# A change to a kernel

A Trainium2 kernel in Tile. Each change is traced through the code before it is run; then its result is given, and at the end why.

## The inputs

From the reference program:

~~~python
D_MODEL = 1024
BATCH = 1
SEQ = 512
DEPTH = 2
S5_WIDTH = D_MODEL // 2
S5_GROUP = 16
S5_GROUPS = S5_WIDTH // S5_GROUP
S5_STATE = 64
DT_MIN = 1e-3
DT_MAX = 1e-1
SB_WIDTH = D_MODEL - S5_WIDTH
SB_HEAD_DIM = 64
SB_HEADS = SB_WIDTH // SB_HEAD_DIM
SB_BLOCK = 128
EVEN_IN = S5_WIDTH + 3 * SB_WIDTH
CONV_WIDTH = D_MODEL
CONV_SIZE = 31
FFN_HIDDEN = 4 * D_MODEL
N_EVEN = (DEPTH + 1) // 2
N_ODD = DEPTH // 2
DEEPNORM_ALPHA = (2 * DEPTH) ** 0.25
DEEPNORM_BETA = (8 * DEPTH) ** -0.25
LN_EPS = 1e-5
kernel_name = "s5_stickbreak_conformer_deepnorm_hybrid"
~~~

The reference program's inputs, by name, type and shape:

~~~text
x: float32 [1, 512, 1024]
ln1_g: float32 [2, 1024]
ln1_b: float32 [2, 1024]
ln2_g: float32 [2, 1024]
ln2_b: float32 [2, 1024]
ffn_w1: float32 [2, 1024, 4096]
ffn_b1: float32 [2, 4096]
ffn_w2: float32 [2, 4096, 1024]
ffn_b2: float32 [2, 1024]
mix_w_in: float32 [1, 1024, 2048]
mix_b_in: float32 [1, 2048]
s5_lambda_re: float32 [1, 32, 64]
s5_lambda_im: float32 [1, 32, 64]
s5_log_dt: float32 [1, 32]
s5_b_re: float32 [1, 32, 64, 16]
s5_b_im: float32 [1, 32, 64, 16]
s5_c_re: float32 [1, 32, 16, 64]
s5_c_im: float32 [1, 32, 16, 64]
s5_d: float32 [1, 512]
s5_w_glu: float32 [1, 512, 1024]
s5_b_glu: float32 [1, 1024]
mix_w_out: float32 [1, 1024, 1024]
mix_b_out: float32 [1, 1024]
conv_w_pw1: float32 [1, 1024, 2048]
conv_b_pw1: float32 [1, 2048]
conv_w_dw: float32 [1, 31, 1024]
conv_b_dw: float32 [1, 1024]
conv_ln_g: float32 [1, 1024]
conv_ln_b: float32 [1, 1024]
conv_w_pw2: float32 [1, 1024, 1024]
conv_b_pw2: float32 [1, 1024]
~~~

## The kernel

This version passes the check below. Parts that the changes do not touch are left out, as marked.

~~~python
import math
from contextlib import ExitStack
import concourse.bass as bass
import concourse.tile as tile
from concourse import mybir
from concourse.masks import make_identity
from concourse._compat import with_exitstack
F32 = mybir.dt.float32
F32R = mybir.dt.float32r
I32 = mybir.dt.int32
AF = mybir.ActivationFunctionType
ALU = mybir.AluOpType
PSUM = bass.MemoryType.PSUM
P = 128
T = 512
H = 256
D = 1024
KT = D // P
ALPHA = 4.0 ** 0.25
EPS = 1e-5
MAGIC = 12582912.0
LOG2E = 1.4426950408889634
LN2HI = 0.693359375
LN2LO = -2.12194440e-4
INV2PI = 0.15915494309189535
C1 = 6.28125
C2 = 0.0019350051879882812
C3 = 3.0199159819e-07
TWOPI = 6.2831850
GELU_C = 0.7978845608028654
GELU_A = 0.044715
CONV = 31
PE_TAPS = ((0, 0, 24, 0, 0, 24, 31, 31), (0, 0, 0, 0, 0, 0, 31, 31))
PARTS = (5, 4)
CONV_ORDER = "d2 g0 g1 v0 v0 g2 v0 v0 g3 p2 v1 c2 x0 v1 v1 v1 m2 f2 v0 g4 v1 v3 v3 g5 d5 v3 g6 p5 d7 d6 v3 c5 v3 m5 f5 g70 p6 v40 v40 c6 v40 m6 f6 v40 p70 c70 u71 m70 f70 M0 g71 v41 Q0 v41 p71 n0 n0 n0 n0 v41 t c71 v41 t m71 f71 t t M1 t Q1 n1 n1 n1 n1".split()
SPLIT_TILES = 1
FFN_BLOCKS = ((8, 8, 8, 8), (8, 8, 6, 4, 6))
LEAD = 6
TOGETHER = {'fl1': 2}
LN_ON_V = "abcd"
KEEP_FROM = 8
AHEAD = (5, 4)
FJ = 3
BEFORE = (1, 3, 1, 2)
MIX_BUFS = (3, 4, 1, 3, 3)
WARM = 24
QK_BUFS = (2, 2, 1, 1)
SP_BUFS = {"A": 1, "B": 2, "C": 2}
TABLES_FIRST = (0, 1, 2, 3)
ORDER = "q0 k0 v0 G0 s0 a0sB a0sC a0t q1 k1 y0 a0wB0 a0wC0 a0wC1 a0wB1 a0sA a0vC r G1 w0 s1 a0wA0 v1 a0wA1 a0vB a1sC a1sB y1 q2 a0vA a1wC0 a1wC1 e0 G2 a1sA s2 k2 a1wB0 a0e a1t v2 a1wB1 a1vC y2 a1vB e1 a1wA0 a2sB a1wA1 q3 a1vA a1e e2 G3 a2sC s3 k3 a2wB1 a2t a2wC0 a2wC1 a2vC a2sA a2wB0 R y3 e3 v3 a3sC a2wA0 a2vB a2wA1 a3sB l0 a2vA a2e a3wC0 a3wC1 l1 a3t a3sA a3wB1 l2 l3 a3wA0 a3vC a3wB0 a3wA1 o0 o1 o2 o3 o4 o5 a3vB a3vA a3e o6 o7".split()
class Weights:
    def __init__(self, tc, ahead):
        self.tc, self.nc, self.ahead = tc, tc.nc, ahead
        self.slots, self.units, self.raw, self.urgent, self.fence, self.hold = [], [], None, True, None, False
        self.done, self.got, self.chunk, self.ready, self.kept = 0, 0, {}, {}, {}
    def add_slots(self, pool, n):
        self.slots += [(pool, len(self.slots) + i) for i in range(n)]
    def fetch(self, i):
        key, src, nk, ncol, off, width = self.units[i]
        if key not in self.chunk:
            self.chunk[key] = self.raw.tile([P, nk, width], F32, tag="raw", name=f"raw{i}", bufs=2)
            self.nc.sync.dma_start(self.chunk[key], src)
    def prep_to(self, n):
        if self.urgent:
            with self.tc.high_priority():
                self._prep(n)
        else:
            self._prep(n)
    def _prep(self, n):
        nc = self.nc
        while self.done < min(n, len(self.units)):
            key, src, nk, ncol, off, width = self.units[self.done]
            if key[0] == "split":
                pool, s = self.slots[self.done % len(self.slots)]
                w = tuple(pool.tile([P, nk, ncol], F32R, tag=f"w{x}{s}", name=f"w{x}{self.done}", bufs=1) for x in ("hi", "lo"))
                for x, d in zip(w, self.kept[key[1]]):
                    nc.gpsimd.dma_start(x, d)
                self.ready[self.done] = w
                self.done += 1
                continue
            self.fetch(self.done)
            raw = self.chunk[key][:, :, off : off + ncol]
            pool, s = self.slots[self.done % len(self.slots)]
            hi = pool.tile([P, nk, ncol], F32R, tag=f"whi{s}", name=f"whi{self.done}", bufs=1)
            lo = pool.tile([P, nk, ncol], F32R, tag=f"wlo{s}", name=f"wlo{self.done}", bufs=1)
            if key[0] == "q":
                i0 = nc.scalar.mul(hi, raw, 0.125).ins
                i1 = nc.vector.scalar_tensor_tensor(lo, raw, 0.125, hi.bitcast(F32), op0=ALU.mult, op1=ALU.subtract).ins
            else:
                i0 = nc.scalar.copy(hi, raw).ins
                i1 = nc.vector.tensor_sub(lo, raw, hi.bitcast(F32)).ins
            if self.fence:
                self.tc.add_manual_dep(i0, self.fence[0], NOSYNC, reason="behind the layer norm")
                self.tc.add_manual_dep(i1, self.fence[1], NOSYNC, reason="behind the layer norm")
            self.ready[self.done] = (hi, lo)
            self.done += 1
    def keep(self, i):
        w = self.next()
        self.kept[i] = tuple(self.tc.dram_tile([P, *w[0].shape[1:]], F32, name=f"kept{x}{i}") for x in "hl")
        for x, d in zip(w, self.kept[i]):
            self.nc.sync.dma_start(d, x.bitcast(F32))
    def first(self):
        self._prep(1)
        self.got += 1
        return self.ready.pop(0)
    def next(self):
        self.prep_to(self.got + 1 + (0 if self.hold else self.ahead))
        r = self.ready.pop(self.got)
        self.got += 1
        return r
def units_of(name, w, k0, nk, cols, width):
    ncol = 1024 // nk
    out = []
    for c in cols:
        base = c // width * width
        src = w[k0 * P : (k0 + nk) * P, base : base + width].rearrange("(k p) n -> p k n", p=P)
        out.append(((name, k0, base), src, nk, ncol, c - base, width))
    return out
SET = {AF.Sin: "trig_and_small", AF.Exp: "natural_log_exp_and_others", AF.Ln: "natural_log_exp_and_others",
       AF.Tanh: "sigmoid_and_others", AF.Sigmoid: "sigmoid_and_others", AF.Silu: "silu_and_others",
       AF.Abs_reciprocal_sqrt: "abs_reciprocal_sqrt_and_small"}
NOSYNC = mybir.DependencyInfo(mybir.DependencyClass.NoSync, mybir.DependencyReason.DATA)
class Act:
    def __init__(self, tc):
        self.tc, self.nc, self.cur, self.load, self.run = tc, tc.nc, None, None, []
    def __call__(self, out, in_, func, **kw):
        want = SET.get(func)
        if want is None:
            return self.nc.scalar.activation(out, in_, func, **kw).ins
        if want != self.cur:
            load = self.nc.scalar.preload_act_table_set(want).ins
            for name in self.run:
                self.tc.add_manual_dep(load, name, NOSYNC, reason="table set")
            self.cur, self.load, self.run = want, load, []
        ins = self.nc.scalar.activation(out, in_, func, **kw).ins
        self.tc.add_manual_dep(ins, self.load.name, NOSYNC, reason="table set")
        self.run.append(ins.name)
@with_exitstack
def kernel_body(ctx: ExitStack, tc: tile.TileContext, a: dict, out: bass.AP):
    nc = tc.nc
    act = Act(tc)
    V, S, G, PE = nc.vector, nc.scalar, nc.gpsimd, nc.tensor
    cst = ctx.enter_context(tc.tile_pool(name="cst", bufs=1))
    pgp = ctx.enter_context(tc.tile_pool(name="pgp", bufs=1))
    def const(shape, name, dt=F32):
        return cst.tile(shape, dt, tag=name, name=name)
    def page(name, dt=F32R):
        return pgp.tile([P, T], dt, tag="pg", name=name, bufs=24)
    X = [const([P, T], f"X{j}") for j in range(KT)]
# ... lines 150 to 170 left out
    PV = const([P, nrow], "PV")
    bq8 = const([P, 4], "bq8")
    PB = const([P, 16], "PB")
    def pv(n, i):
        if n == "mix_b_in":
            return PB[:, i : i + 1]
        return PV[:, vrow[n] + i : vrow[n] + i + 1]
    def split(hi, lo, src):
        i0 = S.copy(hi, src).ins
        i1 = V.tensor_sub(lo, src, hi.bitcast(F32)).ins
        return i0.name, i1.name
    def gemm(ps, w, ksl, xs, c0, c1, start=True, stop=True):
        hi, lo = w
        n = len(xs)
        for k in range(n):
            xh, xl = xs[k]
            for i, (u, v) in enumerate(((hi, xh), (hi, xl), (lo, xh))):
                ins = PE.matmul(ps[:, c0:c1], u[:, k, ksl], v[:, c0:c1], start=start and k == 0 and i == 0,
                                stop=stop and k == n - 1 and i == 2).ins
        return ins
    wpool = ctx.enter_context(tc.tile_pool(name="mw", bufs=1))
    mix = ExitStack()
    mps = mix.enter_context(tc.tile_pool(name="mps", bufs=2, space=PSUM))
    att = mix.enter_context(tc.tile_pool(name="att", bufs=2))
    s5 = mix.enter_context(tc.tile_pool(name="s5", bufs=1))
# ... lines 196 to 206 left out
    def psum(tag, name, bufs):
        return mps.tile([P, T], F32, tag=tag, name=name, bufs=bufs)
    def mm(name):
        return psum("mm", name, MIX_BUFS[0])
    def zz(name):
        return psum("z", name, MIX_BUFS[1])
    def s5ps(name):
        return psum("z", name, MIX_BUFS[1])
    nat = s5.tile([96, P], F32, tag="nat", name="nat")
    V.memset(nat, 0.0)
    brow = s5.tile([16, P], F32, tag="brow", name="brow")
    S.dma_start(nat[0:16, :], a["s5_lambda_re"][0].rearrange("(r g) n -> r (g n)", g=2))
    S.dma_start(nat[16:32, :], a["s5_lambda_im"][0].rearrange("(r g) n -> r (g n)", g=2))
    nsm = s5.tile([96, 34], F32, tag="nsm", name="nsm")
# ... lines 221 to 225 left out
    W = Weights(tc, 2)
    W.add_slots(wpool, 3)
    W.raw, W.units = s5, units
# ... lines 229 to 231 left out
    with tc.high_priority():
        for j in range(KT):
            tag, bufs = (("spt", MIX_BUFS[3]), ("wt", MIX_BUFS[4]), ("q", QK_BUFS[0]), ("k", QK_BUFS[1]))[(0, 1, 0, 1, 0, 1, 3, 2)[j]]
            xt = att.tile([P, 4, P], F32, tag=tag, name=f"xin{j}", bufs=bufs)
            nc.sync.dma_start(xt, a["x"][0][:, P * j : P * (j + 1)].rearrange("(b p) f -> p b f", p=P))
            xin.append(xt)
    W.fetch(1)
    Braw = s5.tile([P, 2, 16, 16], F32, tag="Braw", name="Braw")
    Craw = [s5.tile([P, 4, P], F32, tag="sp", name=f"Craw{i}", bufs=6) for i in range(2)]
    for i, n in enumerate(("re", "im")):
        nc.sync.dma_start(Braw[:, i], a[f"s5_b_{n}"][0].rearrange("(r g) n q -> (g n) r q", g=2))
        csrc = a[f"s5_c_{n}"][0].rearrange("(i g) p n -> (g p) i n", i=4)
# ... lines 244 to 246 left out
    for i in range(WARM):
        ready = PE.transpose(warm[:, :P], ident, ident).ins
    xs, w0, u0 = [], None, mm("u0")
    def u0_part(k, after):
        xh, xl = xs[k]
        for i, (u, v) in enumerate(((w0[0], xh), (w0[0], xl), (w0[1], xh))):
            ins = PE.matmul(u0, u[:, k], v, start=k == 0 and i == 0, stop=k == KT - 1 and i == 2).ins
            tc.add_manual_dep(ins, after, NOSYNC, reason="order of the first products")
            after = ins.name
        return ins
    u0_last = ready
    for j in range(KT):
        ps = (mm if j % 2 else s5ps)(f"xT{j}")
        for b in range(4):
            ins = PE.transpose(ps[:, b * P : (b + 1) * P], xin[j][:, b, :], ident).ins
            if j == 0 or j > 2:
                tc.add_manual_dep(ins, u0_last.name, NOSYNC, reason="order of the first products")
        xh, xl = page(f"x0h{j}"), page(f"x0l{j}")
        with tc.high_priority():
            W.fence = split(xh, xl, ps)
            if j == 0:
                W.fence = None
                w0 = W.first()
        S.copy(X[j], ps)
        xs.append((xh, xl))
        if j > 1:
            u0_last = u0_part(j - 2, ins.name)
        if j == 2:
            parp = zz("parp")
            ins = PE.transpose(parp[:, :96], nat, ident[:96, :96]).ins
            tc.add_manual_dep(ins, u0_last.name, NOSYNC, reason="order of the first products")
            PE.transpose(parp[:, 96:112], brow, ident[:16, :16])
            par = s5.tile([P, 96], F32, tag="par", name="par")
            V.tensor_copy(par, parp[:, :96])
# ... lines 281 to 286 left out
    LR, LI, LDT, DD = par[:, 0:16], par[:, 16:32], par[:, 32:48], par[:, 64:80]
    cnt = [0]
    def small(w=16, dt=F32):
        cnt[0] += 1
        return s5.tile([P, w], dt, tag=f"sm{cnt[0]}", name=f"sm{cnt[0]}")
    def ts(o, x, s1, s2, op0, op1):
        V.tensor_scalar(o, x, s1, s2, op0=op0, op1=op1)
        return o
    def tt(o, x, y, op):
        V.tensor_tensor(o, x, y, op=op)
        return o
    def stt(o, x, s, y, op0, op1):
        V.scalar_tensor_tensor(o, x, s, y, op0=op0, op1=op1)
        return o
    def exps(x):
# ... lines 302 to 309 left out
        ki = ts(small(16, I32), k, 127.0, 8388608.0, ALU.add, ALU.mult)
        p2 = ki.bitcast(F32)
        e = stt(small(), s, 1.0, p2, ALU.add, ALU.mult)
        m = tt(small(), s, p2, ALU.mult)
        em1 = stt(small(), p2, -1.0, m, ALU.add, ALU.add)
        return e, em1
    ts(LR, LR, -1e-4, None, ALU.min, ALU.bypass)
# ... lines 317 to 330 left out
    mr = stt(small(), t1, -2.0, em1, ALU.mult, ALU.add)
    d2, t2 = small(), small()
    tt(d2, LR, LR, ALU.mult)
    tt(t2, LI, LI, ALU.mult)
    tt(d2, d2, t2, ALU.add)
    V.reciprocal(d2, d2)
    cr, ci = small(), small()
    tt(cr, mr, LR, ALU.mult)
    tt(t2, mi, LI, ALU.mult)
    tt(cr, cr, t2, ALU.add)
    tt(cr, cr, d2, ALU.mult)
    tt(ci, mi, LR, ALU.mult)
    tt(t2, mr, LI, ALU.mult)
    tt(ci, ci, t2, ALU.subtract)
    tt(ci, ci, d2, ALU.mult)
    PW = s5.tile([P, 2, 5, 16], F32, tag="PW", name="PW")
    V.memset(PW[:, 0, 0, :], 1.0)
# ... lines 348 to 350 left out
    def cmul(oR, oI, xR, xI, yR, yI, shape):
        m = [s5.tile(shape, F32, tag=f"cm{len(shape)}{i}", name="cm") for i in range(2)]
        tt(m[0], xR, yR, ALU.mult)
        tt(m[1], xI, yI, ALU.mult)
        oR(m[0], m[1])
        tt(m[0], xR, yI, ALU.mult)
        tt(m[1], xI, yR, ALU.mult)
        oI(m[0], m[1])
    def sub_to(o):
        return lambda x, y: tt(o, x, y, ALU.subtract)
    def add_to(o):
        return lambda x, y: tt(o, x, y, ALU.add)
# ... lines 363 to 366 left out
    EE = s5.tile([P, 2, 4, 16], F32, tag="EE", name="EE")
    crb, cib = cr.unsqueeze(1).broadcast_to([P, 4, 16]), ci.unsqueeze(1).broadcast_to([P, 4, 16])
    def rev(o, op):
        def f(x, y):
            for k in range(4):
                tt(o[:, 3 - k, :], x[:, k, :], y[:, k, :], op)
        return f
# ... lines 374 to 383 left out
    cii = s5.tile([P, P], I32, tag="cii", name="cii")
    G.iota(cii, pattern=[[1, P]], base=0, channel_multiplier=0)
    cix = s5.tile([P, P], F32, tag="cix", name="cix")
    V.tensor_copy(cix, cii)
    def q4(x, q):
        return x[:, 4 * q : 4 * q + 4]
    def spage(name, tag="sp", bufs=6):
        return s5.tile([P, 4, P], F32, tag=tag, name=name, bufs=bufs)
    tabs = []
    def tables(q):
# ... lines 394 to 406 left out
        act(tc_, fb, AF.Sin, bias=hpi_c, scale=-TWOPI)
        tabs.append((tc_, ts_))
    for q in TABLES_FIRST:
        tables(q)
    Gx = s5.tile([P, 2, 4, 4, 2, 16], F32, tag="Gx", name="Gx")
    Cx = s5.tile([P, 2, 4, 5, 2, 16], F32, tag="Cx", name="Cx")
    Tx = s5.tile([P, 4, P], F32, tag="Tx", name="Tx")
    Sx = s5.tile([P, 2, 4, P], F32, tag="Sx", name="Sx")
    for t_ in (Gx, Cx, Tx, Sx):
        G.memset(t_, 0.0)
    U = s5.tile([P, 16, P], F32, tag="U", name="U")
    vv = []
    def halves(o, op, neg=False):
        def f(x, y):
            for h in range(2):
                hp = slice(h * 64, h * 64 + 64)
                dst = o[hp, :, :, h, :]
                if neg:
                    stt(dst, x[hp], -1.0, y[hp], ALU.mult, op)
                else:
                    tt(dst, x[hp], y[hp], op)
        return f
    gts = {}
    def s5_tables(q):
# ... lines 431 to 439 left out
        for i in range(2):
            gp = mm(f"gp{q}{i}")
            for r in range(4):
                PE.transpose(gp[:, r * P : (r + 1) * P], Gx[:, i, r].rearrange("p t g q -> p (t g q)"), ident)
            g_ = spage(f"gt{q}{i}", f"gt{i}", 1)
            S.copy(g_, gp.rearrange("p (r c) -> p r c", r=4))
            gt.append(g_)
        gts[q] = gt
        tp = mm(f"tp{q}")
        for i in range(2):
            for r in range(4):
                PE.matmul(tp[32 * r : 32 * r + 32, :P], Gx[:, i, r, 3].rearrange("p g q -> p (g q)"),
                          Cx[:, i, r, 0:4].rearrange("p t g q -> p (t g q)"),
                          start=i == 0, stop=i == 1, tile_position=(0, 32 * r))
        tk = s5.tile([P, P], F32, tag=("cii", "cix")[q % 2], name=f"tk{q}")
# ... lines 455 to 458 left out
    def s5_states(q):
# ... lines 460 to 462 left out
        for r in range(4):
            PE.matmul(vR[:, r * P : (r + 1) * P], gt[0][:, r], U[:, 4 * q + r], start=True, stop=True)
        for r in range(4):
            PE.matmul(vI[:, r * P : (r + 1) * P], gt[1][:, r], U[:, 4 * q + r], start=True, stop=True)
        vRv, vIv = (x.rearrange("p (r c) -> p r c", r=4) for x in (vR, vI))
        m1, m2, m3, m4 = (spage(f"m{k}{q}") for k in range(4))
        tt(m1, vRv, co, ALU.mult)
        tt(m4, vRv, si, ALU.mult)
        tt(m2, vIv, si, ALU.mult)
        tt(m3, vIv, co, ALU.mult)
        tt(m1, m1, m2, ALU.add)
        tt(m3, m3, m4, ALU.subtract)
        dk = spage(f"dk{q}")
        G.affine_select(dk, q4(r4, q).unsqueeze(2).broadcast_to([P, 4, P]), pattern=[[0, 4], [1, P]],
                        compare_op=ALU.is_gt, fill=0.0, base=0, channel_multiplier=0)
        flat = lambda x: x.rearrange("p r c -> p (r c)")
        V.tensor_tensor_scan(flat(m2), flat(dk), flat(m1), 0.0, op0=ALU.mult, op1=ALU.add)
        V.tensor_tensor_scan(flat(m4), flat(dk), flat(m3), 0.0, op0=ALU.mult, op1=ALU.add)
        n1, n2 = spage(f"n1{q}"), spage(f"n2{q}")
        tt(m1, m2, co, ALU.mult)
        tt(n1, m4, si, ALU.mult)
        tt(m3, m4, co, ALU.mult)
        tt(n2, m2, si, ALU.mult)
        tt(Sx[:, 0, :, 1:], m1[:, :, : P - 1], n1[:, :, : P - 1], ALU.subtract)
        tt(Sx[:, 1, :, 1:], m3[:, :, : P - 1], n2[:, :, : P - 1], ALU.add)
    def s5_outputs(q):
        yp = mm(f"yp{q}")
        for r in range(4):
            o = yp[:, r * P : (r + 1) * P]
            PE.matmul(o, Tx[:, r], U[:, 4 * q + r], start=True, stop=False)
            for i in range(2):
                PE.matmul(o, Cx[:, i, r, 1:5].rearrange("p t g q -> p (t g q)"), Sx[:, i, r], start=False, stop=i == 1)
        for r in range(4):
            stt(U[:, 4 * q + r], U[:, 4 * q + r], DD[:, 4 * q + r : 4 * q + r + 1], yp[:, r * P : (r + 1) * P], ALU.mult, ALU.add)
        vv.append(U[:, 4 * q : 4 * q + 4])
    proj_last = []
    Cd = s5.tile([P, 2, 16, 16], F32, tag="Cd", name="Cd")
    def c_states(last):
        with tc.issue_after(last):
            for i in range(2):
                cp = zz(f"cp{i}")
                for b in range(4):
                    PE.transpose(cp[:, b * P : (b + 1) * P], Craw[i][:, b, :], ident)
                cv = cp.rearrange("p (r g q) -> p r g q", g=2, q=16)
                for h in range(2):
                    hp = slice(h * 64, h * 64 + 64)
                    V.tensor_copy(Cd[hp, i], cv[hp, :, h, :])
    def in_proj(tile_i, name):
        w = W.next()
        ps = mm(name)
        proj_last[:] = [gemm(ps, w, slice(0, P), xs, 0, T)]
        return ps, pv("mix_b_in", tile_i)
    Ud = [tc.dram_tile([P, T], F32, name=f"Ud{j}") for j in range(4)]
    for j in range(4):
# ... lines 517 to 519 left out
        up = att.tile([P, T], F32, tag="wt", name=f"ue{j}", bufs=MIX_BUFS[4])
# ... lines 521 to 525 left out
    def rows_to_columns():
        rows = s5.tile([P, 2, P], F32, tag="sp", name="rows", bufs=6)
        G.memset(rows, 0.0)
        for n in vecs:
            src = a[n].rearrange("a (r f) -> (a r) f", f=P)
            r0, m = vrow[n], a[n].shape[0] * a[n].shape[1] // P
            done = 0
            while done < m:
                half, at = divmod(r0 + done, P)
                c = min(m - done, P - at)
                nc.sync.dma_start(rows[at : at + c, half, :], src[done : done + c])
                done += c
        rows_part.append(rows)
    rows_part = []
    def columns():
        rows, pvp = rows_part[0], mm("pvp")
        for i in range(2):
            PE.transpose(pvp[:, i * P : (i + 1) * P], rows[:, i, :], ident)
        V.tensor_copy(PV, pvp[:, :nrow])
    def projected(n, p):
        s = "qkv".index(n)
        ps, b = in_proj(4 + 4 * s + p, f"{n}{p}")
        t_ = att.tile([P, T], F32, tag=n, name=f"{n}{p}", bufs=QK_BUFS[s])
        act(t_, ps, AF.Identity, bias=b if s else bq8[:, p : p + 1])
        return t_
    cat = [None] * KT
    def attention(p):
        made = {}
        def turned(_):
            vps = mm(f"vt{p}")
            v_ = hq[f"v{p}"]
            for b in range(4):
                PE.transpose(vps[:, b * P : (b + 1) * P], v_[:, b * P : (b + 1) * P], ident)
            vt = made["vt"] = att.tile([P, 4, P], F32, tag="vt", name=f"vt{p}", bufs=QK_BUFS[3])
            S.copy(vt, vps.rearrange("p (b c) -> p b c", b=4))
        groups = {}
        for h in range(2):
            groups[f"A{h}"] = ((h, 0, 0),)
            groups[f"B{h}"] = ((h, 1, 0), (h, 3, 384))
            groups[f"C{h}"] = ((h, 2, 0),)
        at = {(h, kb): (g, o) for g, bl in groups.items() for h, kb, o in bl}
        diag = {"A": slice(0, 1), "B": slice(0, 4, 3), "C": slice(0, 1)}
        zs, sps, ws_, summed = {}, {}, {}, [0, 0]
        def mask(x, g):
            x = x.rearrange("p (b c) -> p b c", c=P)[:, diag[g[0]], :]
            return G.affine_select(x, x, pattern=[[0, x.shape[1]], [1, P]], compare_op=ALU.is_gt, fill=0.0,
                                   base=0, channel_multiplier=-1).ins.name
        def scores(c):
            q_, k_ = hq[f"q{p}"], hq[f"k{p}"]
            for h in range(2):
                zs[f"{c}{h}"] = zz(f"z{p}{c}{h}")
            for pair in zip(groups[c + "0"], groups[c + "1"]):
                for h, kb, o in pair:
                    R = slice(64 * h, 64 * h + 64)
                    PE.matmul(zs[f"{c}{h}"][:, o : o + T - P * kb], k_[R, P * kb : P * kb + P], q_[R, P * kb :],
                              start=o == 0, stop=True, skip_group_check=True)
            for h in range(2):
                softened(f"{c}{h}")
        def softened(g):
            n = H if g[0] == "C" else T
            z = zs[g][:, :n]
            sp = att.tile([P, T], F32, tag="spt", name=f"sp{p}{g}", bufs=MIX_BUFS[3])[:, :n]
# ... lines 588 to 592 left out
            hi = att.tile([P, n], F32R, tag=f"sh{g[0]}", name=f"sh{p}{g}", bufs=SP_BUFS[g[0]])
            lo = att.tile([P, n], F32R, tag=f"sl{g[0]}", name=f"sl{p}{g}", bufs=SP_BUFS[g[0]])
            split(hi, lo, sp)
            sps[g] = (hi, lo)
        def weigh(g):
            for h, kb, o in groups[g]:
                for k2 in range(3, kb - 1, -1):
                    g2, o2 = at[h, k2]
                    n = T - P * k2
                    for i in range(2):
                        PE.matmul(zs[g][:, o + P * (k2 - kb) : o + P * (k2 - kb) + n], tri if k2 == kb else negs,
                                  sps[g2][i][:, o2 : o2 + n], start=False, stop=k2 == kb and i == 1, skip_group_check=True)
            n = H if g[0] == "C" else T
            w_ = att.tile([P, T], F32, tag="wt", name=f"w{p}{g}", bufs=MIX_BUFS[4])[:, :n]
            act(w_, zs[g][:, :n], AF.Exp)
            ws_[g] = w_, mask(w_, g)
        def values(c):
            if "av" not in made:
                made["av"] = psum("av", f"av{p}", MIX_BUFS[2])
            for (_, kb, o), _ in zip(groups[c + "0"], groups[c + "1"]):
                for h in range(2):
                    R = slice(64 * h, 64 * h + 64)
                    summed[h] += 1
                    PE.matmul(made["av"][R, P * kb :], made["vt"][:, kb, R], ws_[f"{c}{h}"][0][:, o : o + T - P * kb],
                              start=summed[h] == 1, stop=summed[h] == 4, skip_group_check=True)
        def closed(_):
            ch, cl = page(f"ch{p}"), page(f"cl{p}")
            split(ch, cl, made["av"])
            cat[4 + p] = (ch, cl)
        return {"t": turned, "s": scores, "w": weigh, "v": values, "e": closed}
    ys = []
    Yd = [tc.dram_tile([P, T], F32, name=f"Yd{j}") for j in range(4)]
    def gelu(q):
        g1 = spage(f"g1{q}")
        act(g1, vv[q], AF.Square)
        ts(g1, g1, GELU_A, 1.0, ALU.mult, ALU.add)
        tt(g1, g1, vv[q], ALU.mult)
        act(g1, g1, AF.Tanh, scale=GELU_C)
        stt(g1, g1, 1.0, vv[q], ALU.add, ALU.mult)
        for t in range(4):
            nc.sync.dma_start(Yd[q].rearrange("(r f) (t c) -> t f r c", r=4, t=4)[t], g1[32 * t : 32 * t + 32])
        yf = att.tile([P, T], F32, tag="wt", name=f"yf{q}", bufs=MIX_BUFS[4])
        nc.sync.dma_start(yf, Yd[q])
        yh, yl = page(f"yh{q}"), page(f"yl{q}")
        act(yh, yf, AF.Copy, scale=0.5)
        stt(yl, yf, 0.5, yh.bitcast(F32), ALU.mult, ALU.subtract)
        ys.append((yh, yl))
    glu_ws = []
    def glu(m):
# ... lines 642 to 653 left out
        ch, cl = page(f"gh{m}"), page(f"gl{m}")
        split(ch, cl, o)
        cat[m] = (ch, cl)
    mo_w = []
    def mixed(j):
        if j % 2 == 0:
            mo_w[:] = [W.next()]
        ps = mm(f"acmo0{j}")
        gemm(ps, mo_w[0], slice(j % 2 * P, (j % 2 + 1) * P), cat[0:4], 0, T)
        stt(X[j], X[j], ALPHA, ps, ALU.mult, ALU.add)
    hq, heads = {}, {}
    def mixer_step(o):
        k, p = o[0], int(o[1]) if len(o) > 1 else 0
        if k in "qkv":
            hq[o] = projected(k, p)
        elif k == "w":
            idle = mm(f"idle{p}")
            for i in range(4):
                PE.matmul(idle, negs, xs[0][0], start=True, stop=True)
        elif k == "a":
            if p not in heads:
                heads[p] = attention(p)
            heads[p][o[2]](o[3:])
        else:
            {"G": s5_tables, "s": s5_states, "y": s5_outputs, "e": gelu, "l": glu, "o": mixed}[k](p)
    before, traced = None, nc.cur_bb.bb.instructions
    for o in ORDER:
        at = len(traced)
        if o in "rR":
            (columns if o == "R" else rows_to_columns)()
        else:
            mixer_step(o)
        for ins in traced[at:]:
            if ins.engine == PE.engine:
                if before:
                    tc.add_manual_dep(ins, before, NOSYNC, reason="order of the mixer")
                before = ins.name
    def accum(nps, xk, name, ncol, first=True, cols=((0, T),), keep=lambda j: ()):
        nj = ncol // P
        ws = []
        for c0, c1 in cols:
            for j in range(KT):
                if len(ws) <= j // nj:
                    ws.append(W.next())
                ps = nps(f"ac{name}{c0}{j}")
                gemm(ps, ws[j // nj], slice((j % nj) * P, (j % nj + 1) * P), xk, c0, c1)
# ... lines 700 to 707 left out
    wp2 = ctx.enter_context(tc.tile_pool(name="w2", bufs=1))
    hid = ctx.enter_context(tc.tile_pool(name="hid", bufs=1))
    nps_ = ctx.enter_context(tc.tile_pool(name="nps", bufs=6, space=PSUM))
    sps_ = ctx.enter_context(tc.tile_pool(name="stp", bufs=2, space=PSUM))
    HALVES = ((0, H), (H, T))
    PAD = CONV - 1
    def nps(name):
        return nps_.tile([P, T], F32, tag="n", name=name)
    def stp(name):
        return sps_.tile([P, T], F32, tag="st", name=name)
    def hpage(name, dt=F32R, w=T):
        return hid.tile([P, PAD + T + 2], dt, tag="hid", name=name, bufs=16)[:, :w]
    def tmp(name, dt=F32):
        return hid.tile([P, T], dt, tag="tmp", name=name, bufs=8)
    def new_x(name):
        return [(page(f"{name}h{j}"), page(f"{name}l{j}")) for j in range(KT)]
# ... lines 724 to 732 left out
    for layer in range(2):
        if layer:
            units += [(("split", i), None, 8, 128, 0, 0) for i in range(24 + LEAD)]
        k0 = 0
        for nb in FFN_BLOCKS[layer]:
            for m in range(k0, k0 + nb, 4):
                units += units_of(f"f1{layer}", a["ffn_w1"][layer], 0, 8, range(max(m, LEAD * layer) * P, min(m + 4, k0 + nb) * P, 128), 256)
                if layer == 0 and m >= KEEP_FROM:
                    keep_at["f", m + 3] = kept[n : n + 2]
                    units += [later[i] for i in kept[n : n + 2]]
# ... lines 743 to 758 left out
    W.raw, W.urgent, W.ahead = wp2, False, 5
    W.units += units
    class LN:
        def __init__(self, name):
            self.n, self.s = name, {}
        def add(self, j, ys, c0, c1):
            y = ys[j][:, c0:c1]
            if c0 not in self.s:
                self.s[c0] = y
            else:
                if (c0, 0) not in self.s:
                    self.s[c0, 0] = tmp(f"s{self.n}{c0}")[:, c0:c1]
                tt(self.s[c0, 0], self.s[c0], y, ALU.add)
                self.s[c0] = self.s[c0, 0]
        def colmean(self, srcs, c0, c1, nm, other):
            last = other() if other else None
            ps = stp(f"{nm}p{self.n}{c0}")[:, c0:c1]
            with tc.issue_after(last) if last else ExitStack():
                for i, src in enumerate(srcs):
                    PE.matmul(ps, ones, src, start=i == 0, stop=i == len(srcs) - 1)
            return ps
        def norm(self, ys, c0, c1, others=(None, None)):
            return self.scale(self.centre(ys, c0, c1, others[0]), c0, c1, others[1])
        def centre(self, ys, c0, c1, other=None):
            mu = self.colmean([self.s[c0]], c0, c1, "m", other)
            sq = []
            for j, y in enumerate(ys):
                tt(y[:, c0:c1], y[:, c0:c1], mu, ALU.subtract)
                sq.append(tmp(f"sq{self.n}{c0}{j}")[:, c0:c1])
                act(sq[j], y[:, c0:c1], AF.Square)
            for j in range(0, KT, 2):
                tt(sq[j], sq[j], sq[j + 1], ALU.add)
            return sq[::2]
        def scale(self, sq, c0, c1, other=None):
            var = self.colmean(sq, c0, c1, "v", other)
            r, t_ = tmp(f"r{self.n}{c0}")[:, c0:c1], tmp(f"t{self.n}{c0}")[:, c0:c1]
            rsqrt(r, t_, var)
            return r
    def rsqrt(r, t_, var):
        act(r, var, AF.Abs_reciprocal_sqrt, bias=eps_c)
        stt(t_, var, EPS, r, ALU.add, ALU.mult)
        tt(t_, t_, r, ALU.mult)
        stt(r, t_, -3.0, r, ALU.add, ALU.mult)
    def ln_to_x(ln, c0, c1, g, b, xs, others):
        r = ln.norm(X, c0, c1, others)
        for j in range(KT):
            y, (xh, xl) = X[j][:, c0:c1], (t_[:, c0:c1] for t_ in xs[j])
            stt(y, y, pv(g[0], g[1] + j), r, ALU.mult, ALU.mult)
            bj = pv(b[0], b[1] + j)
            la = act(xh, y, AF.Identity, bias=bj)
            lv = V.scalar_tensor_tensor(xl, y, bj, xh.bitcast(F32), op0=ALU.add, op1=ALU.subtract).ins
        W.fence = (la.name, lv.name)
    def res_bias(name, b, nxt):
        o = const([P, KT], name)
        stt(o, PV[:, vrow[b[0]] + b[1] : vrow[b[0]] + b[1] + KT], ALPHA,
            PV[:, vrow[nxt[0]] + nxt[1] : vrow[nxt[0]] + nxt[1] + KT], ALU.mult, ALU.add)
        return o
    class Tail:
        def __init__(self, xk, ln, bias):
            self.xk, self.ln, self.bias, self.done = xk, ln, bias, 0
            self.ws = [W.next() for _ in range(len(xk))]
            W.fence = None
        def run(self, n):
            nj = KT // len(self.xk)
            for _ in range(n):
                h, j = divmod(self.done, KT)
                c0, c1 = HALVES[h]
                ps = nps(f"tl{self.ln.n}{c0}{j}")
                last = gemm(ps, self.ws[j // nj], slice((j % nj) * P, (j % nj + 1) * P), self.xk, c0, c1)
                x = X[j][:, c0:c1]
                if self.bias is None:
                    tt(x, ps[:, c0:c1], x, ALU.add)
                else:
                    stt(x, ps[:, c0:c1], self.bias[:, j : j + 1], x, ALU.add, ALU.add)
                self.ln.add(j, X, c0, c1)
                self.done += 1
            return last
    class Lead:
        def __init__(self, n, xs, name):
            self.n, self.xs, self.name, self.held = n, xs, name, []
        def run(self, n):
            for _ in range(n):
                W.hold = True
                self.held.append((W.next(), nps(f"{self.name}{len(self.held)}")))
                W.hold = False
                w, ps = self.held[-1]
                last = gemm(ps, w, slice(0, P), self.xs, *HALVES[0])
            return last
        def finish(self):
            self.run(self.n - len(self.held))
            n, (c0, c1) = TOGETHER.get(self.name, 0), HALVES[1]
            for k, (xh, xl) in enumerate(self.xs):
                for (hi, lo), ps in self.held[:n]:
                    for i, (u, v) in enumerate(((hi, xh), (hi, xl), (lo, xh))):
                        PE.matmul(ps[:, c0:c1], u[:, k, :], v[:, c0:c1], start=k == 0 and i == 0, stop=k == KT - 1 and i == 2)
            for w, ps in self.held[n:]:
                gemm(ps, w, slice(0, P), self.xs, c0, c1)
            W.prep_to(W.got + 2)
            W.fence = None
            return [ps for _, ps in self.held]
    def tail_norm_lead(xk, name, bias, g, b, lead_n, lead_name, then=None):
        ln = LN(name)
        t = Tail(xk, ln, bias)
        if then:
            then(t)
        t.run(KT - t.done)
        xs = new_x(f"x{name}")
        lead = Lead(lead_n, xs, lead_name)
        ln_to_x(ln, *HALVES[0], g, b, xs, [lambda n=n: t.run(n) for n in BEFORE[:2]])
        t.run(2 * KT - t.done)
        ln_to_x(ln, *HALVES[1], g, b, xs, [lambda n=n: lead.run(n) for n in BEFORE[2:]])
        return xs, lead.finish()
    def ffn1(layer, bi, k0, nb, xs, fps, first=()):
        hs = []
        for i in range(nb):
            m = k0 + i
            if i < len(first):
                ps = first[i]
            else:
# ... lines 878 to 883 left out
            hh, hl = pg_(f"hh{layer}{m}"), pg_(f"hl{layer}{m}")
            split(hh, hl, r)
            hs.append((hh, hl))
            for k in keep_at.get(("f", m), ()) if layer == 0 else ():
                W.keep(k)
# ... lines 889 to 895 left out
    wdw = hid.tile([P, KT, CONV], F32, tag="wdw", name="wdw")
    mask = hid.tile([P, 32], F32, tag="mask", name="mask")
    def taps():
        for f in range(2):
            wn = tmp(f"wn{f}")[:CONV]
            nc.sync.dma_start(wn, a["conv_w_dw"][0][:, f * T : (f + 1) * T])
            ps = stp(f"wd{f}")
            for i in range(4):
                PE.transpose(ps[:, i * 32 : i * 32 + CONV], wn[:, i * P : (i + 1) * P], ident[:CONV, :CONV])
            V.tensor_copy(wdw[:, 4 * f : 4 * f + 4, :], ps[:, :P].rearrange("p (i t) -> p i t", t=32)[:, :, :CONV])
        tt(mask, ident[:, :32], ident[:, 32:64], ALU.add)
        tt(mask, mask, ident[:, 64:96], ALU.add)
        tt(mask, mask, ident[:, 96:], ALU.add)
    k0 = 0
    for bi, nb in enumerate(FFN_BLOCKS[0]):
        if bi == 1:
            taps()
        hs = ffn1(0, bi, k0, nb, xs, nps, first if bi == 0 else ())
        if bi < len(FFN_BLOCKS[0]) - 1:
            accum(nps, hs, f"f0{bi}", 1024 // nb, bi == 0, keep=lambda j: keep_at.get(("a", k0, j), ()))
        k0 += nb
    xs, first = tail_norm_lead(hs, "b", rb[1], ("ln2_g", 0), ("ln2_b", 0), 4, "pl")
    acc = [None] * KT
    hps = [None] * KT
    cps, qs, valued = {}, {}, set()
    def glu_tile(j, c0=0, c1=T, only_value=False):
        if c0 == 0 and (j, c0) not in valued:
            hps[j] = hpage(f"hp{j}", F32, PAD + T)
        if j < 2:
            ps[j] = first[2 * j : 2 * j + 2]
        elif (j, c0) not in valued:
            ws[j], ps[j] = ws[j] or (W.next(), W.next()), (nps(f"pv{j}{c0}"), nps(f"pg{j}{c0}"))
        vps, gps = ps[j]
        if j >= 2:
            if (j, c0) not in valued:
                gemm(vps, ws[j][0], slice(0, P), xs, c0, c1)
            valued.add((j, c0))
            if only_value:
                return
            gemm(gps, ws[j][1], slice(0, P), xs, c0, c1)
        sg = tmp(f"csg{j}{c0}")
        act(sg[:, c0:c1], gps[:, c0:c1], AF.Sigmoid, bias=pv("conv_b_pw1", 8 + j))
        hp = hps[j]
        if c0 == 0:
            V.memset(hp[:, :PAD], 0.0)
        stt(hp[:, PAD + c0 : PAD + c1], vps[:, c0:c1], pv("conv_b_pw1", j), sg[:, c0:c1], ALU.add, ALU.mult)
    def part_of(t, g):
        return slice(32 * g, 32 * g + 32), slice(32 * (t % 4), 32 * (t % 4) + 32)
    def taps_32(j, c0=0, c1=T):
        n = PE_TAPS[c0 > 0][j]
        if not n:
            return
        if not Ds[j]:
            diagonals(j)
        cps[j, c0] = [nps(f"cw{j}{c0}{g}")[:, c0:c1] for g in range(4)]
        for t in range(n):
            for g in range(4):
                R, C = part_of(t, g)
                PE.matmul(cps[j, c0][g][C, :], Ds[j][t // 16][R, t % 16, :], hps[j][R, t + c0 : t + c1], start=t < 4, stop=t >= n - 4,
                          tile_position=(R.start, C.start))
    def diagonals(j):
        most = max(PE_TAPS[0][j], PE_TAPS[1][j])
        Ds[j] = [hpage(f"D{j}{i}", F32, T).rearrange("p (t c) -> p t c", c=32) for i in range(-(-most // 16))]
        for i, D in enumerate(Ds[j]):
            m = min(16, most - 16 * i)
            V.tensor_tensor(D[:, :m], mask.unsqueeze(1).broadcast_to([P, m, 32]),
                            wdw[:, j, 16 * i : 16 * i + m].unsqueeze(2).broadcast_to([P, m, 32]), op=ALU.mult)
    def copies(j, c0=0, c1=T):
        qs[j, c0] = [hpage(f"cq{j}{c0}{g}", F32, T)[:, c0:c1] for g in range(4)]
        for q, ps_ in zip(qs[j, c0], cps[j, c0]):
            S.copy(q, ps_)
    def merge(j, c0=0, c1=T):
        cps[j, c0] = stp(f"cn{j}{c0}")[:, c0:c1]
        for g in range(4):
            PE.matmul(cps[j, c0][32 * g : 32 * g + 32, :], mask, qs[j, c0][g], start=True, stop=True, tile_position=(0, 32 * g))
    def taps_dve(j, c0=0, c1=T, part=0, parts=1):
        hp, n = hps[j], PE_TAPS[c0 > 0][j]
        if c0 == 0 and part == 0:
            acc[j] = page(f"cy{j}", F32), hpage(f"cz{j}", F32) if n < CONV else None
        y, z = (x and x[:, c0:c1] for x in acc[j])
        if n == CONV:
            act(y, cps[j, c0], AF.Identity, bias=pv("conv_b_dw", j))
            return
        if part == 0:
            t = CONV - 1
            act(y, hp[:, t + c0 : t + c1], AF.Identity, bias=pv("conv_b_dw", j), scale=wdw[:, j, t : t + 1])
            t = CONV - 2
            last["opened"] = act(z, hp[:, t + c0 : t + c1], AF.Copy, scale=wdw[:, j, t : t + 1])
        todo = list(enumerate(range(CONV - 3, n - 1, -1)))
        for i, t in todo[len(todo) * part // parts : len(todo) * (part + 1) // parts]:
            o = (y, z)[i % 2]
            stt(o, hp[:, t + c0 : t + c1], wdw[:, j, t : t + 1], o, ALU.mult, ALU.add)
        if part == parts - 1:
            tt(y, y, z, ALU.add)
            if n:
                tt(y, y, cps[j, c0], ALU.add)
    ln = LN("c")
    n = KT - SPLIT_TILES
    ws, ps, last = [None] * KT, [None] * KT, {}
    Ds, part, cs_ = [None] * KT, {}, []
    queue, traced = {}, nc.cur_bb.bb.instructions
    def in_order(at):
        for ins in traced[at:]:
            if ins.engine in (PE.engine, V.engine, S.engine):
                if ins.engine in queue:
                    tc.add_manual_dep(ins, queue[ins.engine].name, NOSYNC, reason="order of the convolution")
                queue[ins.engine] = ins
    def scaled_x():
        for i in range(KT):
            act(X[i], X[i], AF.Identity, bias=rb[2][:, i : i + 1], scale=ALPHA)
    def add(j, halves):
        for c0, c1 in halves:
            ln.add(j, [x and x[0] for x in acc], c0, c1)
    norms, split_done = {}, {}
    def centred(h):
        norms[h] = ln.centre([x[0] for x in acc], *HALVES[h])
    def scaled_var(h):
        norms[h] = ln.scale(norms[h], *HALVES[h])
        cs_[:] = cs_ or new_x("cs")
    def normalised(h, j0, j1):
        c0, c1 = HALVES[h]
        def out(j):
            split_done[h, j] = split(cs_[j][0][:, c0:c1], cs_[j][1][:, c0:c1], acc[j][0][:, c0:c1])
        for j in range(j0, j1):
            y = acc[j][0][:, c0:c1]
            tt(y, y, norms[h], ALU.mult)
            if j:
                out(j - 1)
            act(y, y, AF.Silu, bias=pv("conv_ln_b", j), scale=pv("conv_ln_g", j))
        if j1 == KT:
            out(KT - 1)
            if h == 0:
                W.fence = split_done[h, FJ]
    def step(o, t=None):
        if o == "t":
            t.run(1)
            return
        k, j, (c0, c1) = o[0], int(o[1]), HALVES[int(o[2])] if len(o) > 2 else (0, T)
        if k == "g":
            W.ahead = AHEAD[j >= n]
            glu_tile(j, c0, c1)
        elif k == "u":
            W.ahead = AHEAD[j >= n]
            glu_tile(j, c0, c1, True)
        elif k == "p":
            taps_32(j, c0, c1)
        elif k == "d":
            diagonals(j)
        elif k == "c":
            copies(j, c0, c1)
        elif k == "m":
            merge(j, c0, c1)
        elif k == "x":
            scaled_x()
        elif k == "f":
            taps_dve(j, c0, c1)
            add(j, ((c0, c1),) if len(o) > 2 else HALVES)
        elif k == "M":
            centred(j)
        elif k == "Q":
            scaled_var(j)
        elif k == "n":
            part[o] = part.get(o, 0) + 2
            normalised(j, part[o] - 2, part[o])
        else:
            parts = PARTS[len(o) > 2]
            part[o] = part.get(o, 0) + 1
            taps_dve(j, c0, c1, part[o] - 1, parts)
            if part[o] == parts:
                add(j, ((c0, c1),) if len(o) > 2 else HALVES)
    def run(order, t=None):
        for o in order:
            at = len(traced)
            step(o, t)
            in_order(at)
    split_at = CONV_ORDER.index("t")
    run(CONV_ORDER[:split_at])
    def the_rest(t):
        run(CONV_ORDER[split_at:], t)
    W.ahead = AHEAD[0]
    xs, first = tail_norm_lead(cs_, "d", None, ("ln1_g", 8), ("ln1_b", 8), LEAD, "fl1", the_rest)
    XT = [None] * KT
    def residual():
        for j in range(KT):
            tt(X[j], xs[j][0].bitcast(F32), xs[j][1].bitcast(F32), ALU.add)
            act(X[j], X[j], AF.Identity, bias=pv("ffn_b2", 8 + j), scale=ALPHA)
        for f in range(2):
            pss = [nps(f"xt{b}{f}") for b in range(4)]
            for b in range(4):
                for i in range(4):
                    PE.transpose(pss[b][:, i * P : (i + 1) * P], X[4 * f + i][:, b * P : (b + 1) * P], ident)
            for b in range(4):
                XT[2 * b + f] = X[4 * f + b]
                S.copy(X[4 * f + b], pss[b])
    def ffn2_tok(ps, hs, b, ws, f):
        nk = len(hs)
        for k in range(nk):
            hh, hl = (t_[:, b * P : (b + 1) * P] for t_ in hs[k])
            wh, wl = (t_[:, k % 2, :] for t_ in ws[k // 2])
            for i, (u, v) in enumerate(((hh, wh), (hl, wh), (hh, wl))):
                PE.matmul(ps, u, v, start=k == 0 and i == 0, stop=k == nk - 1 and i == 2)
    k0 = 0
    for bi, nb in enumerate(FFN_BLOCKS[1]):
        hs = ffn1(1, bi, k0, nb, xs, stp, first if bi == 0 else ())
        if bi == 0:
            residual()
        if bi < len(FFN_BLOCKS[1]) - 1:
            for f in range(2):
                pss = [nps(f"g{bi}{f}{b}") for b in range(4)]
                for k in range(0, nb, 2):
                    wh, wl = W.next()
                    for b in range(4):
                        for kk in range(2):
                            hh, hl = (t_[:, b * P : (b + 1) * P] for t_ in hs[k + kk])
                            for i, (u, v) in enumerate(((hh, wh), (hl, wh), (hh, wl))):
                                PE.matmul(pss[b], u, v[:, kk, :], start=k + kk == 0 and i == 0,
                                          stop=k + kk == nb - 1 and i == 2)
                for b in range(4):
                    tt(XT[2 * b + f], XT[2 * b + f], pss[b], ALU.add)
        k0 += nb
    gb = []
    for i, n in enumerate(("ln2_g", "ln2_b")):
        for f in range(2):
            t_ = page(f"gb{i}{f}", F32)
            nc.sync.dma_start(t_, a[n][1:2, f * T : (f + 1) * T].broadcast_to([P, T]))
            gb.append(t_)
    for t_ in gb[:2]:
        act(t_, t_, AF.Copy, scale=-0.5)
    ws = [[W.next() for _ in range(nb // 2)] for _ in range(2)]
    moments = {}
    def block(b):
        st = hid.tile([P, 2, 6], F32, tag="bst", name=f"bst{b}", bufs=2)
        mv = hid.tile([P, 4], F32, tag="bmv", name=f"bmv{b}", bufs=2)
        for f in range(2):
            ps = nps(f"h{b}{f}")
            ffn2_tok(ps, hs, b, ws[f], f)
            tt(XT[2 * b + f], XT[2 * b + f], ps, ALU.add)
            V.bn_stats(st[:, f, :], XT[2 * b + f])
        V.bn_aggr(mv[:, 0:2], st)
        rsqrt(mv[:, 2:3], mv[:, 3:4], mv[:, 1:2])
        moments[b] = mv
    def finish(b):
        mv = moments[b]
        ys = [XT[2 * b + f] for f in range(2)]
        for f, y in enumerate(ys):
            stt(y, y, mv[:, 0:1], gb[f], ALU.subtract, ALU.mult)
        for f, y in enumerate(ys):
            stt(y, y, mv[:, 2:3], gb[2 + f], ALU.mult, ALU.add)
            nc.sync.dma_start(out[0][b * P : (b + 1) * P, T * f : T * (f + 1)], y)
    for b in range(4):
        block(b)
        if b:
            finish(b - 1)
    finish(3)
_INS = ["x", "ln1_g", "ln1_b", "ln2_g", "ln2_b", "ffn_w1", "ffn_b1", "ffn_w2", "ffn_b2", "mix_w_in", "mix_b_in",
        "s5_lambda_re", "s5_lambda_im", "s5_log_dt", "s5_b_re", "s5_b_im", "s5_c_re", "s5_c_im", "s5_d", "s5_w_glu",
        "s5_b_glu", "mix_w_out", "mix_b_out", "conv_w_pw1", "conv_b_pw1", "conv_w_dw", "conv_b_dw", "conv_ln_g",
        "conv_ln_b", "conv_w_pw2", "conv_b_pw2"]
def kernel(**inputs):
    import numpy as _np
    import concourse.bacc as _bacc
    import concourse.tile as _tile
    from concourse import mybir as _mybir
    from concourse.bass_utils import run_bass_kernel_spmd as _run
    nc = _bacc.Bacc("TRN2", target_bir_lowering=False, num_devices=1)
    arrays, args = {}, {}
    for name in _INS:
        v = _np.ascontiguousarray(inputs[name])
        arrays[f"in_{name}_dram"] = v
        args[name] = nc.dram_tensor(f"in_{name}_dram", v.shape, _mybir.dt.from_np(v.dtype), kind="ExternalInput").ap()
    o = nc.dram_tensor("out_0_dram", (1, 512, 1024), _mybir.dt.float32, kind="ExternalOutput").ap()
# ... lines 1167 to 1171 left out
~~~

## The check

Each version is built for the chip and then run in the instruction-level simulator with its race detector on. The run must end, and the outputs must be finite and agree with the reference within bounds. A version can fail by a data race, a semaphore race, a deadlock, NaN or inf, wrong values, a read of memory that it has not written, or a refusal by the build. The simulator fills memory that was never written with NaN and refuses most reads of bytes that still belong to an earlier tile. Tile gives a tile its slot at its first write; tiles of one tag take their slots in the order in which the code first writes them, while other ready work may be reordered; a deadlock over slots is found when the kernel is built. The race detector takes semaphore waits and drains, with what follows from them, as order. Queue order serves between TensorE's matmuls and transposes, except in the row-tile case below; on another engine it does not order a compute instruction's write after an earlier compute instruction's read, whatever the distance. It also counts as data races, when nothing orders them, two engines on one PSUM bank and 32-partition quadrant, reads included; two matmuls from different row tiles of one tiling mode into one bank and quadrant; and two Pool instructions in which different Q7 cores both read or both write the same 16 partitions, the cores being counted from each operand's start partition. A wait on an engine's compute instruction covers its earlier compute instructions. Most reads of SBUF or PSUM bytes last written under another tensor's name are refused, padding included.

## Change 1, to the kernel above

~~~diff
--- before.py
+++ after.py
@@ -30,9 +30,9 @@
 GELU_C = 0.7978845608028654
 GELU_A = 0.044715
 CONV = 31
-PE_TAPS = ((0, 0, 24, 0, 0, 24, 31, 31), (0, 0, 0, 0, 0, 0, 31, 31))
+PE_TAPS = ((0, 0, 24, 0, 0, 24, 31, 31), (0, 0, 0, 0, 12, 0, 31, 31))
 PARTS = (5, 4)
-CONV_ORDER = "d2 g0 g1 v0 v0 g2 v0 v0 g3 p2 v1 c2 x0 v1 v1 v1 m2 f2 v0 g4 v1 v3 v3 g5 d5 v3 g6 p5 d7 d6 v3 c5 v3 m5 f5 g70 p6 v40 v40 c6 v40 m6 f6 v40 p70 c70 u71 m70 f70 M0 g71 v41 Q0 v41 p71 n0 n0 n0 n0 v41 t c71 v41 t m71 f71 t t M1 t Q1 n1 n1 n1 n1".split()
+CONV_ORDER = "d2 g0 g1 v0 v0 g2 v1 v0 v0 g3 p2 v1 c2 x0 v1 v1 v0 g4 m2 f2 v1 v3 v3 g5 d5 v3 g6 p5 d7 d6 v3 c5 v3 g70 m5 f5 p6 v40 d4 v40 c6 v40 u71 m6 f6 v40 p70 c70 v41 m70 f70 p41 M0 g71 v41 Q0 c41 p71 m41 n0 n0 n0 n0 v41 t c71 v41 t m71 f71 t M1 Q1 n1 n1 n1 n1".split()
 SPLIT_TILES = 1
 FFN_BLOCKS = ((8, 8, 8, 8), (8, 8, 6, 4, 6))
 LEAD = 6
~~~

### Trace

1. Diff in order.
   - `PE_TAPS[1][4]` goes 0 → 12: the second half (columns 256:512) of tile 4 takes 12 taps on TensorE. It touches `D4`, `cw4256*` (tag "n", 6 banks), `cq4256*` (tag "hid", 16 slots) and `cn4256` (tag "st", 2 banks).
   - `CONV_ORDER`: `v1`, `g4`, `m2 f2`, `g70`, `u71` and the first `v41` move; `d4 p41 c41 m41` are added; two `t` are dropped.

2. Do the step counts still match `PARTS = (5, 4)`? v0: 2+2+1=5. v1: 1+1+2+1=5. v3: 2+1+1+1=5. v40: 4. v41: after c70, after g71, after the n0s, after c71, so 4. n0 and n1 are four each. All parts run once, and `add` runs at each last part.

3. Are all 31 taps covered once for (4, 256)? `taps_dve` has n=12. Part 0 does t=30 into y and t=29 into z; `range(28, 11, -1)` is 17 taps, split 4,4,4,5. PE does 0..11. `z` exists because `acc[4]` is made in the first `v40`, with n=0 < 31. The last part adds `cps[4, 256]`, which `m41` replaced with the merged tile before that last `v41`. Coverage is complete.

4. `taps_32(4, 256, 512)`: t=0..3 have start, t=8..11 stop, and column strip t%4 gets t, t+4, t+8. Each g owns a bank, so row tiles never share one; the Trainium skill makes the zero region bank × quadrant, so the four starts in a bank are independent. The rhs is columns 256..511 at t=0 and 267..522 at t=11, inside the 542 written by g4's memset and `stt`.

5. `diagonals(4)`: most = max(0, 12) = 12, one page, `D[:, :12]` written. PE reads `Ds[4][t // 16]` only at index 0, t<12, so no unwritten column. `d4` precedes `p41`, and `wdw` came from `taps()`.

6. "n" banks: does the moved `u71` overflow six? u71 first writes `pv7256` (1) after c6 freed p6's four. p70 makes 5; c70 leaves 1. p41 makes 5; g71's gate tile is first written then, making 6, exactly the limit. g71's Sigmoid and `stt` leave 4, c41 leaves 0, p71 takes 4, one `t` makes 5, c71 releases. It fits without waiting on anything later in the chains.

7. "st" banks: `cn4256` lives from m41 to the last v41. In between come n0, v41, t, c71, none of which takes "st". Q0's variance bank is consumed before m41; m71 and M1 come after. cn2, cn5, cn6, cn70 are each consumed by the next step.

8. "hid" slots, by hand: D2 two, hp0, hp1, cz0, hp2, cz1, hp3 = 8; p2 frees two, c2 adds four = 10. The last v0 leaves 8, g4 9, m2 5, f2 leaves 4, the last v1 leaves 2. cz3, hp5, D5 two, hp6 = 7; p5 leaves 5; D7 and D6 make 9; c5 13; the last v3 11; g70 12; m5 8; f5 leaves 7. p6 leaves 4 (hp4, D7 two, hp7). cz4 and D4 make 6, c6 10, m6 6, c70 10, m70 6, p41 5, c41 9, p71 6, m41 2. The peak is 13 of 16, and every release is earlier in order.

9. Could the NoSync chains in `in_order` form a cycle? They follow code order on each engine, and every new read has its write earlier: p41→c41→m41→v41. M0 needs all half-0 adds: f70 and the fourth v40 precede it. M1 needs half 1: the last v41 and f71 precede it.

10. "tmp" and "pg": M0, g71, v41, Q0 keep their relative order, so `sq`, `s256`, `csg` have the same life; sq7's slot comes from `tt(sq[j], sq[j], sq[j + 1])`, which does not need sq7. cy pages: 16 xs + 8 = 24; cs pages are first written at n0, after g71's last read of xs.

11. Fewer `t`: three run, then `t.run(KT - t.done)` does five. `split_at` still follows all n0, so `split_done[0, FJ]` and `cs_` exist when `Tail` is built. Weight pairs are taken in the same g order, and g71 releases pair 7 before the tail needs slots.

12. Cross-engine conflicts: c41 reads banks p41 filled and the merge writes other tiles. The new V add has one PSUM input, legal on VectorE. The merge's K=128 tiles write separate quadrants.

13. Weighing: no fault was found. The riskiest access is g71's sixth "n" bank while the cw4256 tiles are held; it fits at six, and `S.copy(q, ps_)` in c41 releases four before p71. The forecast is a pass, with the residual doubt in omitted lines.

Verdict before the run: it passes the check (chance of passing: 90 in 100).

### Result

The version passed the check.

## Why change 1 passed

A near version deadlocked:

~~~text
DeadlockException: Deadlock detected!
Tile raw155_8680 (needed by I-8681, InstDMACopy from kernel.py::62) is waiting for a slot of tag 'raw' of pool 'w2' (bufs=2); all of that tag's slots are held by raw152_8621, raw154_8674.
Tile whi145_7622 (needed by I-7624, InstDMACopy from kernel.py::77) is waiting for a slot of tag 'whi1' of pool 'mw' (bufs=1); all of that tag's slots are held by whi137_6590.
Tile wlo145_7623 (needed by I-7625, InstDMACopy from kernel.py::77) is waiting for a slot of tag 'wlo1' of pool 'mw' (bufs=1); all of that tag's slots are held by wlo137_6591.
[cut]
~~~

From that version to this one:

~~~diff
--- before.py
+++ after.py
@@ -33,5 +33,5 @@
 PE_TAPS = ((0, 0, 24, 0, 0, 24, 31, 31), (0, 0, 0, 0, 12, 0, 31, 31))
 PARTS = (5, 4)
-CONV_ORDER = "d2 g0 g1 v0 v0 g2 v1 v0 v0 g3 p2 v1 c2 x0 v1 v1 v0 g4 m2 f2 v1 v3 v3 g5 d5 v3 g6 p5 d7 d6 v3 c5 v3 g70 m5 f5 p6 v40 d4 v40 c6 v40 u71 m6 f6 v40 p70+g71 c70 v41 m70 f70 M0 p41 v41 Q0 c41 p71 m41 n0 n0 n0 n0 v41 t c71 v41 t m71 f71 t M1 Q1 n1 n1 n1 n1".split()
+CONV_ORDER = "d2 g0 g1 v0 v0 g2 v1 v0 v0 g3 p2 v1 c2 x0 v1 v1 v0 g4 m2 f2 v1 v3 v3 g5 d5 v3 g6 p5 d7 d6 v3 c5 v3 g70 m5 f5 p6 v40 d4 v40 c6 v40 u71 m6 f6 v40 p70 c70 v41 m70 f70 p41 M0 g71 v41 Q0 c41 p71 m41 n0 n0 n0 n0 v41 t c71 v41 t m71 f71 t M1 Q1 n1 n1 n1 n1".split()
 SPLIT_TILES = 1
 FFN_BLOCKS = ((8, 8, 8, 8), (8, 8, 6, 4, 6))
@@ -995,6 +995,6 @@
     Ds, part, cs_ = [None] * KT, {}, []
     queue, traced = {}, nc.cur_bb.bb.instructions
-    def in_order(group):
-        for ins in group:
+    def in_order(at):
+        for ins in traced[at:]:
             if ins.engine in (PE.engine, V.engine, S.engine):
                 if ins.engine in queue:
@@ -1066,23 +1066,7 @@
     def run(order, t=None):
         for o in order:
-            parts = []
-            for x in o.split("+"):
-                at = len(traced)
-                step(x, t)
-                parts.append(traced[at:])
-            if len(parts) > 1:
-                parts[:] = [mixed_up(*parts)]
-            in_order(parts[0])
-    def mixed_up(long, short):
-        a, b = ([i for i in x if i.engine == PE.engine] for x in (long, short))
-        rest = [i for x in (long, short) for i in x if i.engine != PE.engine]
-        r = []
-        for i, ins in enumerate(a):
-            r.append(ins)
-            while b and len(b) * len(a) > (len(a) - 1 - i) * n_short(short):
-                r.append(b.pop(0))
-        return r + rest
-    def n_short(x):
-        return sum(i.engine == PE.engine for i in x)
+            at = len(traced)
+            step(o, t)
+            in_order(at)
     split_at = CONV_ORDER.index("t")
     run(CONV_ORDER[:split_at])
~~~

The riskiest place is the six-bank tag "n" around `g71` and `p41`. `pv7256` plus four `cw4256` tiles make five; `pg7256` makes six. `g71`'s readers then free two, and `S.copy(q, ps_)` in `c41` frees four before `p71`. `in_order` follows `traced[at:]`, so chain order and first-write order agree.

The near version breaks that agreement. Its `mixed_up` interleaves 124 matmuls of `p70` (31 × 4) with 24 of `g71` (8 × 3). After the first, `len(b) * len(a) > (len(a) - 1 - i) * n_short(short)` is 2976 > 2952. The first `g71` matmul, which first writes `pg7256`, is therefore chained ahead of the second `p70` matmul, which first writes `cw701`. In the code `p70` is traced first, so `pg7256` must get its "n" slot after `cw701` to `cw703`. Each waits for the other.

The rule is Tile's first-write order within one tag, stated with the check; the edge comes from the code. The message is cut and prints only stalled weight tiles, such as `whi145` behind `whi137`; likely these are knock-on waits. The passing version runs `p70` and `g71` as separate steps, without reordering.

On a chip. No chip run of this version is shown, and a pass in the simulator leaves that open.

The trace in hindsight. The forecast was right. Step 6 decided it, with step 9: the "n" count reaches exactly six, and every chained read follows its write in code order. The recounted totals agree: five or four parts per tile, 17 VectorE taps split 4, 4, 4, 5, a "hid" peak of 13 of 16, and 16 + 8 = 24 pages. The result settles the doubt over omitted lines for this build and simulator run, including slot waits for the new `cq4256` and `cn4256` tiles. Step 9 did not spell out that chain order must also match the first-write order of a tag, the point the near version shows.

To carry over. When a change chains instructions on one engine in an order other than the traced one, check that the first writes of tiles sharing a tag still come in the order in which the code writes them, even where the slot count fits.
